# A change to a kernel

A Trainium2 kernel in Tile for eight cores. Each change is traced through the code before it is run; then its result is given, and at the end why.

## The inputs

From the reference program:

~~~python
D_MODEL = 2048
BATCH = 1
SEQ = 256
DEPTH = 1
CHUNK = 64
EPS = 1e-6
GLA_HEADS = 4
GLA_WIDTH = D_MODEL // 2
GLA_DV = GLA_WIDTH // GLA_HEADS
GLA_DK = GLA_DV // 2
GLA_QK = GLA_HEADS * GLA_DK
GLA_GATE_RANK = 16
GLA_TAU = 16.0
MLSTM_HEADS = 4
MLSTM_WIDTH = D_MODEL - GLA_WIDTH
MLSTM_DV = MLSTM_WIDTH // MLSTM_HEADS
MLSTM_DK = MLSTM_DV // 2
MLSTM_QK = MLSTM_HEADS * MLSTM_DK
CONV_WIDTH = 4
IN_SPLITS = (GLA_QK, GLA_QK, GLA_WIDTH, GLA_WIDTH, GLA_GATE_RANK,
             MLSTM_QK, MLSTM_QK, MLSTM_WIDTH, MLSTM_WIDTH, MLSTM_HEADS, MLSTM_HEADS)
IN_COLS = sum(IN_SPLITS)
PEER_HEADS = 8
N_KEYS = 128
N_EXPERTS = N_KEYS * N_KEYS
PEER_QDIM = 256
PEER_TOPK = 16
PEER_BLOCK = 128
PLE_DIM = 256
kernel_name = "hybrid_gla_mlstm_peer_ple"
_drawn_inputs = setup_float32
def setup_float32(seed: int = 0) -> dict:
    key = jax.random.key(0)
    ks = jax.random.split(key, 24)
    f32 = jnp.float32
    def nrm(k, shape, scale):
        return jax.random.normal(k, shape, f32) * scale
    def gain(k, shape):
        return 1.0 + 0.02 * jax.random.normal(k, shape, f32)
    return {
        "x": nrm(ks[0], (BATCH, SEQ, D_MODEL), 1.0),
        "p": nrm(ks[1], (DEPTH, BATCH, SEQ, PLE_DIM), 1.0),
        "norm_mix": gain(ks[2], (DEPTH, D_MODEL)),
        "w_in": nrm(ks[3], (DEPTH, D_MODEL, IN_COLS), D_MODEL ** -0.5),
        "gla_gate_up": nrm(ks[4], (DEPTH, GLA_GATE_RANK, GLA_QK), GLA_GATE_RANK ** -0.5),
        "gla_gate_bias": nrm(ks[5], (DEPTH, GLA_QK), 0.1),
        "gla_norm": gain(ks[6], (DEPTH, GLA_WIDTH)),
        "mlstm_conv_w": nrm(ks[7], (DEPTH, CONV_WIDTH, 2 * MLSTM_QK), CONV_WIDTH ** -0.5),
        "mlstm_conv_b": nrm(ks[8], (DEPTH, 2 * MLSTM_QK), 0.02),
        "mlstm_igate_bias": nrm(ks[9], (DEPTH, MLSTM_HEADS), 0.1),
        "mlstm_fgate_bias": 3.0 + 3.0 * jax.random.uniform(ks[10], (DEPTH, MLSTM_HEADS), f32),
        "mlstm_norm": gain(ks[11], (DEPTH, MLSTM_WIDTH)),
        "w_out": nrm(ks[12], (DEPTH, GLA_WIDTH + MLSTM_WIDTH, D_MODEL), (GLA_WIDTH + MLSTM_WIDTH) ** -0.5),
        "norm_ffn": gain(ks[13], (DEPTH, D_MODEL)),
        "peer_query": nrm(ks[14], (DEPTH, D_MODEL, PEER_HEADS * PEER_QDIM), D_MODEL ** -0.5),
        "peer_sub_keys": nrm(ks[15], (DEPTH, PEER_HEADS, 2, N_KEYS, PEER_QDIM // 2), (PEER_QDIM // 2) ** -0.5),
        "peer_u": nrm(ks[16], (DEPTH, N_EXPERTS, D_MODEL), D_MODEL ** -0.5),
        "peer_v": nrm(ks[17], (DEPTH, N_EXPERTS, D_MODEL), 0.5),
        "norm_ple": gain(ks[18], (DEPTH, D_MODEL)),
        "w_ple": nrm(ks[19], (DEPTH, PLE_DIM, D_MODEL), PLE_DIM ** -0.5),
        "w_ple_gate": nrm(ks[20], (DEPTH, D_MODEL, D_MODEL), D_MODEL ** -0.5),
        "norm_final": gain(ks[21], (D_MODEL,)),
    }
def setup_float32(seed=0):
    import zlib
    import numpy as np
    out = dict(_drawn_inputs(seed))
    spreads = {}
    factors = {'gla_norm': 24.06,
     'mlstm_conv_b': 3.103,
     'mlstm_igate_bias': 64.0,
     'mlstm_norm': 26.463,
     'norm_ple': 200.0,
     'norm_final': 21.194,
     'norm_ffn': 9.271}
    for name, (base, spread) in spreads.items():
        noise = np.random.default_rng([zlib.crc32(name.encode()), seed]).standard_normal(out[name].shape)
        drawn = base * np.exp(spread * noise) if base else spread * noise
        out[name] = __import__('jax').numpy.asarray(drawn.astype(out[name].dtype))
    for name, factor in factors.items():
        out[name] = (out[name] * factor).astype(out[name].dtype)
    return out
def setup_inputs():
    return {k: jnp.asarray(v).astype(jnp.bfloat16) for k, v in setup_float32(0).items()}
~~~

## The kernel

This version passes the check below. Parts that the changes do not touch are left out, as marked.

~~~python
from contextlib import ExitStack
import concourse.bass as bass
from concourse import mybir
from concourse.masks import make_identity
BF = mybir.dt.bfloat16
F32 = mybir.dt.float32
I32 = mybir.dt.int32
ACT = mybir.ActivationFunctionType
ALU = mybir.AluOpType
ALL = ("core_a", "core_b", "hbm")
GROUPS = [list(range(8))]
EPS = 1e-6
DUMP = None
def input_shard_spec():
    return {
        "w_out": (None, None, ALL),
        "norm_ffn": (None, ALL),
        "norm_ple": (None, ALL),
        "norm_final": (ALL,),
        "peer_query": (None, None, ALL),
        "peer_sub_keys": (None, ALL, None, None, None),
        "peer_u": (None, ALL, None),
# ... lines 23 to 26 left out
def kernel(tc, ins, outs):
# ... lines 28 to 32 left out
    def dump(name, ap, shape, dt):
        if DUMP is not None:
            d = nc.dram_tensor("dbg_" + name, shape, dt)
            nc.sync.dma_start(out=d.ap() if hasattr(d, "ap") and callable(d.ap) else d[:], in_=ap)
    with tc.manual_schedule(), tc.sbuf_pool(name="sb", bufs=1) as sb, tc.psum_pool(name="ps", bufs=1) as ps:
# ... lines 38 to 41 left out
        def mm(name="mm", cols=512):
            return ps.tile([128, cols], F32, name=name, tag="mm", bufs=4)
        def trp(n, parts=128):
            return ps.tile([128, n, 128], BF, name="trp", tag="tr", bufs=2)
        def rst_of(dst, ssum, scale):
            nc.scalar.activation(dst, ssum, ACT.Ln, scale=scale, bias=epsc[:dst.shape[0], :])
            nc.scalar.activation(dst, dst, ACT.Exp, scale=-0.5)
        nc.scalar.preload_act_table_set("natural_log_exp_and_others")
        vm = s1p.tile([16, 128], BF, name="vm")
        nc.scalar.dma_start(out=vm[:], in_=ins["norm_mix"][0].rearrange("(k p) -> k p", p=128))
        ident = sb.tile([128, 128], BF, name="ident")
        make_identity(nc, ident[:])
        ident_f = sb.tile([128, 128], F32, name="ident_f")
        nc.vector.tensor_copy(ident_f[:], ident[:])
        ones_bf = sb.tile([128, 128], BF, name="ones_bf")
        nc.vector.memset(ones_bf[:], 1.0)
        ones_f = sb.tile([128, 128], F32, name="ones_f")
        nc.vector.memset(ones_f[:], 1.0)
        epsc = sb.tile([128, 1], F32, name="epsc")
        nc.vector.memset(epsc[:], EPS)
        mhalf = sb.tile([128, 1], F32, name="mhalf")
        nc.vector.memset(mhalf[:], -0.5)
        x = ins["x"][0]
        xt = sx.tile([128, 2, 2048], BF, name="xt")
# ... lines 66 to 68 left out
        wq = s1p.tile([128, 16, 128], BF, name="wq")
        wk = s1p.tile([128, 16, 128], BF, name="wk")
        wv = s1p.tile([128, 16, 256], BF, name="wv")
        wg = s1p.tile([128, 16, 256], BF, name="wg")
        wl = s1p.tile([128, 16, 16], BF, name="wl")
# ... lines 74 to 81 left out
        vs = s1p.tile([10, 128], BF, name="vs")
        vn = s1p.tile([6, 128], BF, name="vn")
        brow = s1p.tile([128, 8], BF, name="brow")
        gup = s1p.tile([17, 128], BF, name="gup")
# ... lines 86 to 95 left out
        gnG = s1p.tile([128, 256], BF, name="gnG")
        gnM = s1p.tile([128, 256], BF, name="gnM")
        nc.sync.dma_start(out=gnG[:], in_=ins["gla_norm"][:, bass.ds(hd * 256, 256)].to_broadcast([128, 256]))
        nc.sync.dma_start(out=gnM[:], in_=ins["mlstm_norm"][:, bass.ds(hd * 256, 256)].to_broadcast([128, 256]))
        xs = s1p.tile([128, 2, 256], BF, name="xs")
        nc.sync.dma_start(out=xs[:], in_=x.rearrange("(a p) c -> p a c", p=128)[:, :, bass.ds(pid * 256, 256)])
        wo = sb.tile([128, 16, 256], BF, name="wo", tag="wo")
        nc.sync.dma_start(out=wo[:], in_=ins["w_out"][0].rearrange("(k p) c -> p k c", p=128))
        ptk = sb.tile([128, 2, 256], BF, name="ptk")
        nc.sync.dma_start(out=ptk[:], in_=ins["p"][0][0].rearrange("(a p) c -> p a c", p=128))
        sk = sb.tile([128, 2, 128], BF, name="sk")
        nc.sync.dma_start(out=sk[:], in_=ins["peer_sub_keys"][0][0].rearrange("a n d -> n a d"))
        wpl = sb.tile([128, 2, 256], BF, name="wpl")
        nc.sync.dma_start(out=wpl[:], in_=ins["w_ple"][0].rearrange("(k p) c -> p k c", p=128))
        NPE = 2
        ust = []
        def load_u(eng, e, lo=0, hi=2048):
            if len(ust) == e:
                ust.append(sb.tile([128, 2048], BF, name="ust", tag="ust", bufs=2))
            eng.dma_start(out=ust[e][:, lo:hi], in_=ins["peer_u"][0][e * 128:(e + 1) * 128, lo:hi])
        load_u(nc.sync, 0)
        wqy = sb.tile([128, 16, 256], BF, name="wqy")
        def load_wqy(eng, h):
            eng.dma_start(out=wqy[:, h * 8:h * 8 + 8, :], in_=ins["peer_query"][0].rearrange("(k p) c -> p k c", p=128)[:, h * 8:h * 8 + 8, :])
        load_wqy(nc.sync, 0)
        v0t = sb.tile([128, 16, 256], BF, name="v0t")
        pv = ins["peer_v"][0].rearrange("(e p) c -> p e c", p=128)
        tri = s1p.tile([128, 256], F32, name="tri")
        SC = 128.0 ** -0.5
# ... lines 125 to 127 left out
        mbig = s1p.tile([128, 256], F32, name="mbig")
# ... lines 129 to 131 left out
        io_i = sb.tile([128, 128], I32, name="io_i")
        nc.gpsimd.iota(io_i[:], [[1, 128]], base=0, channel_multiplier=0)
        io_b = sb.tile([128, 128], BF, name="io_b")
        code = sb.tile([128, 69], I32, name="code")
# ... lines 136 to 141 left out
        def warm(n, tag="sm"):
            w_ = mm("warm", 128) if tag == "mm" else ps.tile([128, 128], F32, name="warm", tag="sm", bufs=2)
            for _ in range(n):
                nc.tensor.matmul(w_[:, :], ident[:], ones_bf[:], start=True, stop=True)
        gTb = s1p.tile([32, 256], BF, name="gTb")
        nc.vector.memset(gTb[:], 1.0)
        warm(16)
        vmp = ps.tile([128, 16], BF, name="vmp", tag="sm", bufs=2)
        nc.tensor.transpose(vmp[:], vm[:], ident[:16, :16])
        vmt = sb.tile([128, 16], F32, name="vmt")
        nc.vector.tensor_copy(vmt[:], vmp[:])
        xnT = s1p.tile([128, 16, 256], BF, name="xnT")
        sst = sb.tile([128, 2], F32, name="sst")
        rst = sb.tile([128, 2], F32, name="rst")
        xsq = sx.tile([128, 2048], BF, name="xsq")
# ... lines 157 to 167 left out
        rX = s1p.tile([128, 256], F32, name="rX")
        gk_p = ps.tile([128, 2, 16], F32, name="gk_p", tag="sm", bufs=2)
        def gates_tok(tt):
            for k in range(16):
                nc.tensor.matmul(gk_p[:, tt, :], xnT[:, k, tt * 128:(tt + 1) * 128], wl[:, k, :], start=k == 0, stop=k == 15)
        qpad = s1p.tile([128, 260], BF, name="qpad")
        kpad = s1p.tile([128, 260], BF, name="kpad")
        nc.gpsimd.memset(qpad[:, 0:4], 0.0)
        nc.gpsimd.memset(kpad[:, 0:4], 0.0)
        vtp = ps.tile([128, 10], BF, name="vtp", tag="sm", bufs=2)
        nc.tensor.transpose(vtp[:], vs[:], ident[:10, :10])
        vh = s1p.tile([128, 10], F32, name="vh")
        q_p = mm("q_p", 256)
        def proj_h(p_, w, lo, hi):
            for k in range(lo, hi):
                nc.tensor.matmul(p_[:, :], w[:, k, :], xnT[:, k, :], start=k == 0, stop=k == 15)
        proj_h(q_p, wq, 0, 8)
        gates_tok(0)
        dgf = [sb.tile([128, 128], F32, name="dgf", tag="dgf", bufs=2) for _ in range(2)]
# ... lines 187 to 189 left out
        r_p = ps.tile([128, 256], F32, name="r_p", tag="sm", bufs=2)
# ... lines 191 to 193 left out
        gates_tok(1)
        proj_h(q_p, wq, 12, 16)
        gk = s1p.tile([128, 2, 16], F32, name="gk")
        nc.vector.tensor_copy(vh[:], vtp[:])
        dg = s1p.tile([128, 8, 128], BF, name="dg")
        for w in range(8):
            nc.gpsimd.tensor_scalar(dg[:, w, :], ident[:], vh[:, w:w + 1], None, ALU.mult)
        gsel = s1p.tile([128, 2, 2], F32, name="gsel")
        for c in range(2):
# ... lines 203 to 205 left out
        nc.vector.tensor_tensor(qpad[:, 4:260], q_p[:, :], rX[:], ALU.mult)
        k_p = mm("k_p", 256)
        proj_h(k_p, wk, 0, 3)
        v1 = s1p.tile([128, 2, 257], BF, name="v1")
        nc.gpsimd.memset(v1[:, :, 256:257], 1.0)
        sg = s1p.tile([128, 2, 256], F32, name="sg")
        pre = s1p.tile([128, 2, 256], F32, name="pre")
        def evac_k(k_p):
            nc.vector.tensor_tensor(kpad[:, 4:260], k_p[:, :], rX[:], ALU.mult)
        def proj_t(w, tt, name, p_=None, lo=0, hi=16):
            p_ = mm(name, 256) if p_ is None else p_
            for k in range(lo, hi):
                nc.tensor.matmul(p_[:, 0:256], xnT[:, k, tt * 128:(tt + 1) * 128], w[:, k, :], start=k == 0, stop=k == 15)
            return p_
        def evac_v(v_p, tt):
            nc.scalar.activation(v1[:, tt, 0:256], v_p[:, :], ACT.Copy, scale=rst[:, tt:tt + 1])
        def gate_pre(g_p, tt):
            nc.vector.tensor_scalar(pre[:, tt, :], g_p[:, :], rst[:, tt:tt + 1], -80.0, ALU.mult, ALU.max)
            sigm(sg[:, tt, :], pre[:, tt, :])
        def sigm(dst, src):
            nc.scalar.activation(dst, src, ACT.Exp, scale=-1.0)
            nc.scalar.activation(dst, dst, ACT.Ln, bias=1.0)
            nc.scalar.activation(dst, dst, ACT.Exp, scale=-1.0)
        y = s1p.tile([128, 2, 256], BF, name="y")
        yscr = s1p.tile([128, 256], F32, name="yscr")
        ssy = sb.tile([128, 2], F32, name="ssy")
        yT = s1p.tile([128, 2, 2, 128], BF, name="yT")
        def y_transpose(tt):
            t = ps.tile([128, 2, 128], BF, name="yt_p", tag="sm", bufs=2)
            for f in range(2):
                nc.tensor.transpose(t[:, f, :], y[:, tt, f * 128:(f + 1) * 128], ident[:])
            nc.vector.tensor_copy(yT[:, tt].rearrange("p f t -> p (f t)"), t[:].rearrange("p a t -> p (a t)"))
        h1 = sb.tile([128, 2, 2, 128], F32, name="h1")
        xg = s1p.tile([128, 2, 2, 128], F32, name="xg")
        vt = sb.tile([128, 6], F32, name="vt")
        def residual():
            t = ps.tile([128, 4, 128], BF, name="xt_p", tag="sm", bufs=2)
            for tt in range(2):
                for f in range(2):
                    nc.tensor.transpose(t[:, tt * 2 + f, :], xs[:, tt, f * 128:(f + 1) * 128], ident[:])
            vnp = ps.tile([128, 6], BF, name="vnp", tag="sm", bufs=2)
            nc.tensor.transpose(vnp[:], vn[:], ident[:6, :6])
            nc.scalar.copy(h1[:].rearrange("p a f t -> p (a f t)"), t[:].rearrange("p a t -> p (a t)"))
            nc.scalar.copy(vt[:], vnp[:])
        oy = s1p.tile([128, 2, 256], F32, name="oy")
        def residual_gain():
            nc.vector.tensor_tensor(xg[:], h1[:], vt[:, 0:2].unsqueeze(1).unsqueeze(3).to_broadcast([128, 2, 2, 128]), ALU.mult)
        UT = [sb.tile([128, 16, 256], BF, name="uta", tag="uta", bufs=4) for _ in range(NPE // 2)]
        def pe_transpose(e):
            for step in pe_transpose_steps(e):
                step()
        def pe_transpose_steps(e):
            ts = []
            def tr(h):
                ts.append(trp(8))
                for k in range(8):
                    d = h * 8 + k
                    nc.tensor.transpose(ts[h][:, k, :], ust[e][:, d * 128:(d + 1) * 128], ident[:])
            def ev(h):
                dst = UT[e // 2][:, h * 8:h * 8 + 8, (e % 2) * 128:(e % 2) * 128 + 128]
                if h == 0:
                    nc.vector.tensor_copy(dst, ts[h][:])
                else:
                    nc.scalar.copy(dst, ts[h][:])
            return [lambda: tr(0), lambda: tr(1), lambda: ev(0), lambda: ev(1)]
        def transposed(src, dst):
            t = trp(4)
            for tt in range(2):
                for f in range(2):
                    nc.tensor.transpose(t[:, tt * 2 + f, :], src[:, tt, f * 128:(f + 1) * 128], ident[:])
            nc.vector.tensor_copy(dst[:].rearrange("p a f t -> p (a f t)"), t[:].rearrange("p a t -> p (a t)"))
        p1x.close()
        with tc.If(ty < 1) as cmp:
            with tc.sbuf_pool(name="arm", bufs=1) as sa:
                gT_p = ps.tile([16, 256], F32, name="gT_p", tag="sm", bufs=2)
                for c in range(2):
                    nc.tensor.matmul(gT_p[:, c * 128:(c + 1) * 128], gk[:, c, :], dgf[c][:], start=True, stop=True)
                nc.scalar.copy(gTb[0:16, :], gT_p[:])
                proj_h(k_p, wk, 3, 7)
                z_p = mm("z_p", 256)
                nc.tensor.matmul(z_p[:, :], gup[:], gTb[0:17, :], start=True, stop=True)
                proj_h(k_p, wk, 7, 16)
                la = sa.tile([128, 256], F32, name="la")
                az = sa.tile([128, 256], F32, name="az")
# ... lines 290 to 293 left out
                b = sa.tile([128, 256], F32, name="b")
                nc.vector.tensor_tensor_scan(out=b[:], data0=la[:], data1=la[:], initial=0.0, op0=ALU.add, op1=ALU.bypass)
                b3 = b[:].rearrange("p (i l) -> p i l", l=32)
                eq = sa.tile([128, 8, 32], F32, name="eq")
# ... lines 298 to 300 left out
                dk = sa.tile([128, 1536], F32, name="dk")
                kd = sa.tile([128, 1536], BF, name="kd")
                kk = sa.tile([128, 1536], BF, name="kk")
# ... lines 304 to 312 left out
                evac_k(k_p)
                v_p = [proj_t(wv, tt, "v_p") for tt in range(2)]
                for tt in range(2):
                    evac_v(v_p[tt], tt)
                g0 = proj_t(wg, 0, "g_p", None, 0, 4)
                qd = sa.tile([128, 256], BF, name="qd")
                nc.vector.tensor_tensor(qd[:], eq[:].rearrange("p i l -> p (i l)"), qpad[:, 4:260], ALU.mult)
                nc.vector.tensor_tensor(kk[:, 0:512].rearrange("p (a n) -> p a n", a=4),
                                        kd[:, 0:512].rearrange("p (a n) -> p a n", a=4),
# ... lines 322 to 326 left out
                s0 = mm("s0", 256)
                s1 = mm("s1", 128)
                for i in range(8):
                    nc.tensor.matmul(s0[:, 32 * i:32 * i + 32], kk[:, offs[i]:offs[i] + 128], qd[:, 32 * i:32 * i + 32],
                                     start=True, stop=True)
                    if i >= 4:
                        nc.tensor.matmul(s1[:, 32 * (i - 4):32 * (i - 4) + 32], kk[:, offs[i] + 128:offs[i] + 256],
                                         qd[:, 32 * i:32 * i + 32], start=True, stop=True)
                p0 = sa.tile([128, 256], BF, name="p0")
                p1 = sa.tile([128, 128], BF, name="p1")
                nc.vector.tensor_tensor(p0[:], s0[:, :], tri[:], ALU.mult)
                nc.vector.tensor_tensor(p1[:], s1[:, :], tri[:, 0:128], ALU.mult)
                proj_t(wg, 0, "g_p", g0, 4, 12)
                op2 = mm("o_p", 512)
                op = [op2[:, 0:256], op2[:, 256:512]]
                nc.tensor.matmul(op[0], p0[:, 0:128], v1[:, 0, 0:256], start=True, stop=True)
                nc.tensor.matmul(op[1], p0[:, 128:256], v1[:, 0, 0:256], start=True, stop=False)
                nc.tensor.matmul(op[1], p1[:], v1[:, 1, 0:256], start=False, stop=True)
                proj_t(wg, 0, "g_p", g0, 12, 16)
                for tt in range(2):
                    nc.scalar.activation(yscr[:], op[tt], ACT.Square, accum_out=ssy[:, tt:tt + 1])
                rst_of(ssy[:], ssy[:], 1.0 / 256)
                gate_pre(g0, 0)
                g1 = proj_t(wg, 1, "g_p")
                def y_gain(tt):
                    nc.vector.scalar_tensor_tensor(out=oy[:, tt, :], in0=op[tt], scalar=ssy[:, tt:tt + 1],
                                                   in1=gnG[:], op0=ALU.mult, op1=ALU.mult)
                def y_silu(tt):
                    nc.vector.tensor_tensor(oy[:, tt, :], oy[:, tt, :], pre[:, tt, :], ALU.mult)
                def y_out(tt):
                    nc.vector.tensor_tensor(y[:, tt, :], oy[:, tt, :], sg[:, tt, :], ALU.mult)
# ... lines 358 to 369 left out
                y_transpose(1)
                st[2]()
                st[3]()
                warm(16)
        with cmp.Else():
            with tc.sbuf_pool(name="arm2", bufs=1) as sa:
                if_p = ps.tile([128, 512], F32, name="if_p", tag="tr", bufs=2)
# ... lines 377 to 380 left out
                proj_h(k_p, wk, 3, 16)
                lf = sa.tile([128, 256], F32, name="lf")
                af = sa.tile([128, 256], F32, name="af")
# ... lines 384 to 388 left out
                fc = sa.tile([128, 256], F32, name="fc")
                nc.vector.tensor_tensor_scan(out=fc[:], data0=lf[:], data1=lf[:], initial=0.0, op0=ALU.add, op1=ALU.bypass)
                c_p = ps.tile([128, 512], F32, name="c_p", tag="tr", bufs=2)
# ... lines 392 to 396 left out
                qkc = sa.tile([128, 512], F32, name="qkc")
# ... lines 398 to 400 left out
                ec = sa.tile([128, 512], F32, name="ec")
                sigm(ec[:], qkc[:])
                evac_v(v_p[0], 0)
                aa = sa.tile([128, 256], F32, name="aa")
                nc.vector.tensor_tensor(aa[:], if_p[:, 0:256], fc[:], ALU.subtract)
                cm = sa.tile([128, 256], F32, name="cm")
                nc.vector.tensor_tensor_scan(out=cm[:], data0=aa[:], data1=aa[:], initial=0.0, op0=ALU.max, op1=ALU.bypass)
                mrow = sa.tile([128, 256], F32, name="mrow")
                col = sa.tile([128, 4], F32, name="col")
                dscr = sa.tile([128, 2, 128], F32, name="dscr")
                wx = sa.tile([128, 384], F32, name="wx")
                nc.gpsimd.tensor_tensor(wx[:, 0:256], cm[:], mbig[:], ALU.add)
                nc.gpsimd.tensor_tensor(wx[:, 256:384], cm[:, 128:256], mbig[:, 0:128], ALU.add)
                def diag(n, src, tt):
                    nc.vector.tensor_tensor_reduce(out=dscr[:, tt, :], in0=src[:, tt * 128:(tt + 1) * 128], in1=ident[:], scale=1.0, scalar=0.0,
                                                   op0=ALU.mult, op1=ALU.add, accum_out=col[:, 2 * n + tt:2 * n + tt + 1])
# ... lines 417 to 419 left out
                qks = sa.tile([128, 512], BF, name="qks")
# ... lines 421 to 426 left out
                s0 = mm("s0", 256)
                s1 = mm("s1", 128)
                nc.tensor.matmul(s0[:, :], qks[:, 256:384], qks[:, 0:256], start=True, stop=True)
                nc.tensor.matmul(s1[:, :], qks[:, 384:512], qks[:, 128:256], start=True, stop=True)
                proj_t(wv, 1, "v_p", v_p[1], 12, 16)
                evac_v(v_p[1], 1)
                p0 = sa.tile([128, 256], BF, name="p0")
                p1 = sa.tile([128, 128], BF, name="p1")
                nc.vector.scalar_tensor_tensor(out=p0[:], in0=s0[:, :], scalar=SC, in1=wx[:, 0:256], op0=ALU.mult, op1=ALU.mult)
                nc.vector.scalar_tensor_tensor(out=p1[:], in0=s1[:, :], scalar=SC, in1=wx[:, 256:384], op0=ALU.mult, op1=ALU.mult)
                g = [ps.tile([128, 512], F32, name="g%d_p" % tt, tag="tr", bufs=2)[:, 0:256] for tt in range(2)]
                proj_t(wg, 0, "g_p", g[0], 0, 5)
                op = [mm("o_p%d" % tt, 257) for tt in range(2)]
                nc.tensor.matmul(op[0][:, :], p0[:, 0:128], v1[:, 0, :], start=True, stop=True)
# ... lines 441 to 444 left out
                dn = sa.tile([128, 2], F32, name="dn")
                dn2 = sa.tile([128, 2], F32, name="dn2")
# ... lines 447 to 460 left out
                def y_out(tt):
                    nc.vector.tensor_tensor(y[:, tt, :], oy[:, tt, :], sg[:, tt, :], ALU.mult)
# ... lines 463 to 475 left out
        HF = [128, 8, 256]
        yA = [sb.tile(HF, BF, name="yA%d" % tt) for tt in range(2)]
        hgA = sb.tile([128, 2, 8, 256], BF, name="hgA")
        sA1 = sb.tile([8, 2, 128], F32, name="sA1")
        pT = sb.tile([128, 2, 2, 128], BF, name="pT")
        ple = sb.tile([128, 2, 256], F32, name="ple")
        kT = sb.tile([128, 2, 128], BF, name="kT")
        def sender(cc):
            def bcast(i, dst, src, **kw):
                inc = cc.remote_dma_broadcast_einops(dst, src, remote_sem=cc.sems[i], **kw)
                cc.wait_inc(cc.sems[i], inc, acquire=[dst])
            return bcast
        def ssq_send(bcast, sqt, n, ssrc, i_s, dst_s):
            s_p = ps.tile([128, 128], F32, name="s_p", tag="sm", bufs=2)
            for f in range(2):
                nc.tensor.matmul(s_p[:, :n], ones_bf[:], sqt[:, f, :n], start=f == 0, stop=f == 1)
            nc.scalar.copy(ssrc, s_p[0:1, :n])
            bcast(i_s, dst_s, ssrc, repeat="R p f -> S (R p) f")
        def gain_send(bcast, acc, gcol, base, hg, i_h, dst_h):
            for f in range(2):
                nc.vector.scalar_tensor_tensor(out=hg[:, f], in0=acc[:, f], scalar=vt[:, gcol + f:gcol + f + 1], in1=base[:, f],
                                               op0=ALU.mult, op1=ALU.add)
            bcast(i_h, dst_h, hg.rearrange("p f t -> p (f t)"), repeat="R p f -> S p R f")
        def squares(h, n):
            sqt = sb.tile([128, 2, 128], BF, name="sqt", tag="sqt", bufs=3)
            nc.scalar.activation(sqt[:, :, :n], h, ACT.Square)
            return sqt
        with tc.collective(replica_groups=GROUPS, shared_outs=[yA[0][:], yA[1][:], hgA[:], sA1[:]], sems=6) as cc:
# ... lines 504 to 510 left out
            hg = s1p.tile([128, 2, 2, 128], BF, name="hg")
            ss1 = sb.tile([1, 2, 128], F32, name="ss1")
# ... lines 513 to 527 left out
            warm(12)
            wgt = sb.tile([128, 16, 256], BF, name="wo", tag="wo")
            pg = ins["w_ple_gate"][0].rearrange("(k p) c -> p k c", p=128)
            qqs = []
            def query(tt, mid=None):
                qq = mm("qq", 256)
                for a in range(2):
                    if a and mid:
                        mid()
                    for k in range(16):
                        nc.tensor.matmul(qq[:, a * 128:(a + 1) * 128], wqy[:, k, a * 128:(a + 1) * 128],
                                         hgA[:, tt, k // 2, (k % 2) * 128:(k % 2) * 128 + 128], start=k == 0, stop=k == 15)
                qqs.append(qq)
            query(0, lambda: ssq_send(bcast, sq[1], 128, ss1[:, 1, :], 5, sA1[:, 1, :]))
            pe_transpose(1)
# ... lines 543 to 545 left out
        def dma_transposes(lo, hi):
            for e in range(lo, hi, 2):
                if e < 8:
                    UT.append(sb.tile([128, 16, 256], BF, name="uta", tag="uta", bufs=4))
                else:
                    UT.append(s2.tile([128, 16, 256], BF, name="utb", tag="utb", bufs=4))
                nc.sync.dma_start_transpose(out=UT[e // 2][:], in_=ins["peer_u"][0][e * 128:(e + 2) * 128, :])
        dma_transposes(NPE, 10)
        nc.sync.dma_start(out=v0t[:, 0:8, :], in_=pv[:, 0:8, 0:256])
        def hgk(k):
            return hgA[:, :, k // 2, (k % 2) * 128:(k % 2) * 128 + 128]
        rB = s2.tile([128, 256], F32, name="rB")
        qhi = s2.tile([128, 2, 2, 128], BF, name="qhi")
        qlo = s2.tile([128, 2, 2, 128], BF, name="qlo")
        qf = s2.tile([128, 2, 2, 128], F32, name="qf")
        Ga = s2.tile([128, 16, 256], BF, name="Ga")
        L = s2.tile([128, 2, 48], BF, name="L")
        LT = s2.tile([16, 3, 256], BF, name="LT")
        query(1)
        t = trp(2)
        for a in range(2):
            nc.tensor.transpose(t[:, a, :], sk[:, a, :], ident[:])
        nc.vector.tensor_copy(kT[:].rearrange("p a n -> p (a n)"), t[:].rearrange("p a n -> p (a n)"))
        nc.vector.tensor_copy(io_b[:], io_i[:])
        rb_p = ps.tile([128, 256], F32, name="rb_p", tag="sm", bufs=2)
        nc.tensor.matmul(rb_p[:, :], ones_f[0:8, :], sA1[:].rearrange("r a t -> r (a t)"), start=True, stop=True)
        rst_of(rB[:], rb_p[:, :], 1.0 / 2048)
        for tt in range(2):
            rb2 = rB[:, tt * 128:(tt + 1) * 128].unsqueeze(1).to_broadcast([128, 2, 128])
            nc.vector.tensor_tensor(qf[:, tt], qqs[tt][:, :].rearrange("p (a t) -> p a t", a=2), rb2, ALU.mult)
            nc.scalar.copy(qhi[:, tt], qf[:, tt])
        for tt in range(2):
            nc.vector.tensor_tensor(qlo[:, tt], qf[:, tt], qhi[:, tt], ALU.subtract)
        def scores(tt):
            sc_p = ps.tile([128, 256], F32, name="sc_p", tag="sm", bufs=2)
            for a in range(2):
                for n, qx in enumerate((qhi, qlo)):
                    nc.tensor.matmul(sc_p[:, a * 128:(a + 1) * 128], qx[:, tt, a, :], kT[:, a, :], start=n == 0, stop=n == 1)
            return sc_p
        def routing(tt, sc_p):
            sp = s2.tile([128, 2, 128], F32, name="sp", tag="sp", bufs=2)
            tv = s2.tile([128, 2, 16], F32, name="tv", tag="tv", bufs=2)
            for a in range(2):
                yield nc.vector.scalar_tensor_tensor(
                    out=sp[:, a, :].bitcast(I32), in0=sc_p[:, a * 128:(a + 1) * 128].bitcast(I32), scalar=-128,
                    in1=io_i[:], op0=ALU.bitwise_and, op1=ALU.bitwise_or)
            for a in range(2):
                yield nc.vector.max(tv[:, a, 0:8], sp[:, a, :])
            for a in range(2):
                yield nc.vector.match_replace(sp[:, a, :], tv[:, a, 0:8], sp[:, a, :], -3e38)
            for a in range(2):
                yield nc.vector.max(tv[:, a, 8:16], sp[:, a, :])
            cand = s2.tile([128, 69], F32, name="cand", tag="cand", bufs=2)
            for (o, a0, na, nb) in ((0, 0, 2, 16), (32, 2, 3, 5), (47, 5, 11, 2)):
                yield nc.vector.tensor_tensor(cand[:, o:o + na * nb].rearrange("p (a b) -> p a b", a=na),
                                              tv[:, 0, a0:a0 + na].unsqueeze(2).to_broadcast([128, na, nb]),
                                              tv[:, 1, 0:nb].unsqueeze(1).to_broadcast([128, na, nb]), ALU.add)
            yield nc.vector.scalar_tensor_tensor(out=cand[:].bitcast(I32), in0=cand[:].bitcast(I32), scalar=-256,
                                                 in1=code[:], op0=ALU.bitwise_and, op1=ALU.bitwise_or)
            ki = s2.tile([128, 2, 16], I32, name="ki", tag="ki", bufs=2)
            top = s2.tile([128, 16], F32, name="top", tag="top", bufs=2)
            yield nc.vector.max(top[:, 0:8], cand[:])
            yield nc.vector.match_replace(cand[:], top[:, 0:8], cand[:], -3e38)
            yield nc.vector.max(top[:, 8:16], cand[:])
            nm = s2.tile([128, 1], F32, name="nm", tag="nm", bufs=2)
            yield nc.vector.tensor_scalar(nm[:], top[:, 0:1], -1.0, None, ALU.mult)
            ex = s2.tile([128, 16], F32, name="ex", tag="ex", bufs=2)
            zs = s2.tile([128, 1], F32, name="zs", tag="zs", bufs=2)
            nc.scalar.activation(ex[:], top[:], ACT.Exp, bias=nm[:], accum_out=zs[:])
            yield nc.vector.tensor_scalar(ki[:], tv[:].bitcast(I32), 127, None, ALU.bitwise_and)
            ab = s2.tile([128, 2, 16], I32, name="ab", tag="ab", bufs=2)
            yield nc.vector.tensor_scalar(ab[:, 0, :], top[:].bitcast(I32), 4, 15, ALU.logical_shift_right, ALU.bitwise_and)
            yield nc.vector.tensor_scalar(ab[:, 1, :], top[:].bitcast(I32), 15, None, ALU.bitwise_and)
            oh = s2.tile([128, 2, 16, 16], F32, name="oh", tag="oh", bufs=2)
            for a in range(2):
                yield nc.vector.tensor_tensor(oh[:, a], ab[:, a, :].unsqueeze(2).to_broadcast([128, 16, 16]),
                                              io_i[:, 0:16].unsqueeze(1).to_broadcast([128, 16, 16]), ALU.is_equal)
            if tt:
                kf = s2.tile([128, 2, 16], F32, name="kf")
                nc.vector.tensor_copy(kf[:], ki[:])
                yield None
                yield nc.gpsimd.tensor_tensor(oh[:], oh[:], kf[:].unsqueeze(2).to_broadcast([128, 2, 16, 16]), ALU.mult)
            else:
                for a in range(2):
                    yield nc.vector.tensor_tensor(oh[:, a], oh[:, a], ki[:, a, :].unsqueeze(1).to_broadcast([128, 16, 16]), ALU.mult)
            with nc.allow_low_precision("small integers"):
                nc.vector.tensor_reduce(L[:, tt, 0:32], oh[:].rearrange("p a s r -> p (a s) r"), axis=mybir.AxisListType.X, op=ALU.add)
            yield nc.vector.reciprocal(zs[:], zs[:])
            yield nc.vector.tensor_scalar(L[:, tt, 32:48], ex[:], zs[:], None, ALU.mult)
        def l_transpose(tt):
            lt_p = ps.tile([16, 3, 128], BF, name="lt_p", tag="sm", bufs=2)
            for v in range(3):
                nc.tensor.transpose(lt_p[:, v, :], L[:, tt, v * 16:(v + 1) * 16], ident[:])
            nc.vector.tensor_copy(LT[:, :, tt * 128:(tt + 1) * 128], lt_p[:])
        a_ps = {}
        def act_mm(e):
            a_ps[e] = mm("a_p", 256)
            for k in range(16):
                nc.tensor.matmul(a_ps[e][:, :].rearrange("p (a t) -> p a t", a=2), UT[e // 2][:, k, (e % 2) * 128:(e % 2) * 128 + 128],
                                 hgk(k), start=k == 0, stop=k == 15)
        def act_evac(e):
            nc.vector.tensor_tensor(Ga[:, e, :], a_ps[e][:, :], rB[:], ALU.mult)
        def act_gelu(e):
            nc.scalar.activation(Ga[:, e, :], Ga[:, e, :], ACT.Gelu_apprx_tanh)
        act_mm(0)
        pair = [routing(tt, scores(tt)) for tt in range(2)]
        def route(n):
            for _ in range(n):
                for r in pair:
                    next(r, None)
        act_evac(0)
        route(6)
        act_mm(1)
        act_evac(1)
        route(4)
        act_mm(2)
        route(6)
        act_mm(3)
        act_evac(2)
        route(20)
        act_mm(4)
        act_mm(5)
        for tt in range(2):
            l_transpose(tt)
        act_evac(3)
        act_evac(4)
        vv, vld = [v0t], []
        def load_v(eng, c, h, after=9):
            if len(vv) == c:
                if c < 5:
                    vv.append(sb.tile([128, 16, 256], BF, name="uta", tag="uta", bufs=4))
                else:
                    vv.append(s2.tile([128, 16, 256], BF, name="utb", tag="utb", bufs=4))
            ld = eng.dma_start(out=vv[c][:, h * 8:h * 8 + 8, :], in_=pv[:, h * 8:h * 8 + 8, c * 256:(c + 1) * 256])
            if len(vld) >= after and after < 9:
                tc.add_manual_dep(ld.ins, vld[-after].ins.name, mybir.DependencyInfo(mybir.DependencyClass.Sync, mybir.DependencyReason.DATA),
                                  reason="keeps the DMA queue short for the exchanges")
            vld.append(ld)
        transposed(ptk, pT)
        act_mm(6)
        lsA = sb.tile([128, 3, 32], BF, name="lsA")
# ... lines 687 to 692 left out
        for tt in range(2):
            pl_p = ps.tile([128, 2, 128], F32, name="pl_p", tag="sm", bufs=2)
# ... lines 695 to 702 left out
        WD = s2.tile([128, 128, 32], BF, name="WD", tag="big8", bufs=1)
        def onehots(g4):
            ohA = s2.tile([128, 4, 128], BF, name="ohA", tag="ohA", bufs=3)
            ohB = s2.tile([128, 4, 128], BF, name="ohB", tag="ohB", bufs=3)
            sl = slice(g4 * 4, g4 * 4 + 4)
            nc.vector.tensor_tensor(ohA[:], lsA[:, 0, sl].unsqueeze(2).to_broadcast([128, 4, 128]),
                                    io_b[:].unsqueeze(1).to_broadcast([128, 4, 128]), ALU.is_equal)
            for q in range(4):
                eng = nc.gpsimd if g4 % 2 and q < 3 else nc.vector
                t = g4 * 4 + q
                eng.tensor_scalar(ohB[:, q, :], io_b[:], lsA[:, 1, t:t + 1], lsA[:, 2, t:t + 1], ALU.is_equal, ALU.mult)
            return ohA, ohB
        def dense_w(g4, oh):
            w_p = ps.tile([128, 512], F32, name="w_p", tag="tr", bufs=2)
            for q in range(4):
                nc.tensor.matmul(w_p[:, q * 128:(q + 1) * 128], oh[1][:, q, :], oh[0][:, q, :], start=True, stop=True)
            nc.scalar.copy(WD[:, :, g4 * 4:g4 * 4 + 4].rearrange("p i q -> p q i"), w_p[:, :].rearrange("p (q i) -> p q i", q=4))
# ... lines 720 to 732 left out
        hpA = [sb.tile([128, 8, 256], BF, name="ust", tag="ust", bufs=2) for _ in range(2)]
        WA = sb.tile([128, 8, 512], BF, name="WA")
        sA2 = sb.tile([8, 256], F32, name="sA2")
        sA3 = sb.tile([8, 256], F32, name="sA3")
        with tc.collective(replica_groups=GROUPS, sems=16,
# ... lines 738 to 747 left out
            for h in range(2):
                nc.sync.dma_start(out=wgt[:, h * 8:h * 8 + 8, :], in_=pg[:, h * 8:h * 8 + 8, :])
            def weigh(tt, lo, hi):
                ge = Ga[:, lo:hi, tt * 128:(tt + 1) * 128].rearrange("p e (r t) -> p e r t", r=4)
                we = WA[:, tt * 4:tt * 4 + 4, lo * 32:hi * 32].rearrange("p r (e t) -> p e r t", e=hi - lo)
                nc.vector.tensor_tensor(ge, ge, we, ALU.mult)
# ... lines 754 to 766 left out
            TG = [(0, 128), (128, 80), (208, 48)]
            LAST = 2
            def part_of(buf, off, n):
                return buf[:].rearrange("p r f -> p (r f)")[:, off:off + 16 * n].rearrange("p (r f) -> p r f", r=8)
# ... lines 771 to 775 left out
            part = [s2.tile([128, 8, 2, n], BF, name="part%d" % g) for g, (t0, n) in enumerate(TG)]
            hp = [s2.tile([128, 2, n], BF, name="hp%d" % g) for g, (t0, n) in enumerate(TG)]
            ss2 = sb.tile([1, 256], F32, name="ss2")
            ss3 = sb.tile([1, 256], F32, name="ss3")
            h1v = [h1[:, 0], h1[:, 1, :, 0:80], h1[:, 1, :, 80:128]]
            dgv = s2.tile([128, 2, 128], BF, name="dgv")
            for f in range(2):
                nc.gpsimd.tensor_scalar(dgv[:, f], ident[:], vt[:, 4 + f:5 + f], None, ALU.mult)
            h1g = s2.tile([128, 2, 208], F32, name="h1g")
            for g in range(2):
                t0, n = TG[g]
                for f in range(2):
                    nc.gpsimd.tensor_scalar(h1g[:, f, t0:t0 + n], h1v[g][:, f], vt[:, 2 + f:3 + f], None, ALU.mult)
            def v_chunks(g, lo, hi):
                t0, n = TG[g]
                for c in range(lo, hi):
                    f_p = ps.tile([128, 2, n], F32, name="f_p", tag="mm", bufs=4)
                    for f in range(2):
                        for e in range(16):
                            nc.tensor.matmul(f_p[:, f, :], vv[c][:, e, f * 128:(f + 1) * 128], Ga[:, e, t0:t0 + n],
                                             start=e == 0, stop=e == 15)
                    if c % 2:
                        nc.vector.tensor_copy(part[g][:, c], f_p[:])
                    else:
                        nc.scalar.copy(part[g][:, c], f_p[:])
                if hi == 8:
                    bcast(1 + g, fA[g], part[g][:].rearrange("p c f t -> p c (f t)"), rearrange="R p S f -> S p R f")
            h2p, sqs, col, rB2, gt, h3g = {}, {}, {}, {}, {}, {}
            rp, rps = {}, {}
            def reduce_h1(g):
# ... lines 806 to 808 left out
                else:
                    r_p = ps.tile([128, 2, n], F32, name="rs_p", tag="sm", bufs=2)
# ... lines 811 to 817 left out
            def reduce(g):
# ... lines 819 to 821 left out
                sqs[g] = sb.tile([128, 2, 128], BF, name="sqt", tag="sqt", bufs=3)
                h2p[g] = s2.tile([128, 2, n], F32, name="h2p_%d" % g)
# ... lines 824 to 836 left out
            def reduce_tail(g):
                t0, n = TG[g]
                if g == LAST:
                    for f in range(2):
                        nc.vector.tensor_tensor(h2p[g][:, f], rp[g][f][:], ple[:, f, t0:t0 + n], ALU.add)
                else:
                    nc.vector.tensor_tensor(h2p[g][:], rps[g], h1v[g], ALU.add)
                    nc.scalar.activation(sqs[g][:, :, :n], h2p[g][:], ACT.Square)
                    nc.vector.tensor_tensor(h2p[g][:], h2p[g][:], ple[:, :, t0:t0 + n], ALU.add)
            def send_ssq2(g):
                t0, n = TG[g]
                ssq_send(bcast, sqs[g], n, ss2[:, t0:t0 + n], 7 + g, sA2[:, t0:t0 + n])
            def column(src, g, name):
                t0, n = TG[g]
                c_p = ps.tile([n, 1], F32, name=name, tag="sm", bufs=2)
                nc.tensor.matmul(c_p[:, :], src[:, t0:t0 + n], ones_f[0:8, 0:1], start=True, stop=True)
                cl = s2.tile([n, 1], F32, name="col", tag="col", bufs=6)
                nc.vector.tensor_scalar(cl[:], c_p[:], 1.0 / 2048, EPS, ALU.mult, ALU.add)
                nc.gpsimd.tensor_tensor(cl[:], cl[:], mhalf[0:n, :], ALU.pow)
                return cl
            def gate_mm(g, lo, hi):
                t0, n = TG[g]
                if lo == 0:
                    gt[g] = ps.tile([128, 2, n], F32, name="gt_p", tag="tr", bufs=2)
                for i in range(lo, hi):
                    f, k = i // 16, i % 16
                    nc.tensor.matmul(gt[g][:, f, :], wgt[:, k, f * 128:(f + 1) * 128],
                                     hA[g][:, k // 2, (k % 2) * n:(k % 2) * n + n], start=k == 0, stop=k == 15)
            def gate_col(g):
                col[g] = column(sA2, g, "c2_p")
            diag = {}
            def gate_diag(g):
                t0, n = TG[g]
                diag[g] = sb.tile([n, n], F32, name="dgf2", tag="dgf2", bufs=2)
                nc.vector.tensor_scalar(diag[g][:], ident[0:n, 0:n], col[g][:, 0:1], None, ALU.mult)
            def gate_row(g):
                t0, n = TG[g]
                rB2[g] = ps.tile([128, n], F32, name="r2_p", tag="sm", bufs=2)
                nc.tensor.matmul(rB2[g][:, :], ones_f[0:n, :], diag[g][:], start=True, stop=True)
            def gate_apply(g):
                t0, n = TG[g]
                h3 = h3g[g] = s2.tile([128, 2, n], BF, name="h3_%d" % g)
                sqs[g] = sb.tile([128, 2, 128], BF, name="sqt", tag="sqt", bufs=3)
                gs = [s2.tile([128, n], F32, name="gs", tag="gs", bufs=4) for _ in range(2)]
                rBs = s2.tile([128, n], F32, name="rBs", tag="rBs", bufs=2)
# ... lines 882 to 890 left out
            def final_send(g):
                t0, n = TG[g]
                t = ps.tile([n, 2, 128], F32, name="o_p", tag="tr", bufs=2)
                for f in range(2):
                    nc.tensor.matmul(t[:, f, :], h3g[g][:, f, :], dgv[:, f, :], start=True, stop=True)
                osl = s2.tile([n, 256], BF, name="osl", tag="osl", bufs=2)
                nc.vector.tensor_copy(osl[:], t[:].rearrange("p a c -> p (a c)"))
                bcast(10 + g, oA[g], osl[:], repeat="R p f -> S p R f")
                ssq_send(bcast, sqs[g], n, ss3[:, t0:t0 + n], 13 + g, sA3[:, t0:t0 + n])
            rc = {}
            def final_rstd(g):
                t0, n = TG[g]
                if g < LAST:
                    rc[g] = column(sA3, g, "c3_p")
                else:
                    c_p = ps.tile([n, 1], F32, name="c4_p", tag="sm", bufs=2)
                    nc.tensor.matmul(c_p[:, :], sA3[:, t0:t0 + n], ones_f[0:8, 0:1], start=True, stop=True)
                    rc[g] = s2.tile([n, 1], F32, name="col", tag="col", bufs=6)
                    rst_of(rc[g][:], c_p[:], 1.0 / 2048)
            def store(g):
                t0, n = TG[g]
                of = s2.tile([n, 8, 256], BF, name="of", tag="of", bufs=2)
                o_v = out[0, t0:t0 + n, :].rearrange("t (r c) -> t r c", r=8)
                if g == LAST:
                    nc.vector.tensor_scalar(of[:, 0:6], oA[g][:, 0:6, :], rc[g][:], None, ALU.mult)
                    nc.scalar.activation(of[:, 6:8], oA[g][:, 6:8, :], ACT.Copy, scale=rc[g][:])
                else:
                    nc.vector.tensor_scalar(of[:], oA[g], rc[g][:], None, ALU.mult)
                nc.sync.dma_start(out=o_v, in_=of[:])
# ... lines 920 to 971 left out
~~~

## The check

Each version is built for the chip and then run in the instruction-level simulator with its race detector on. The run must end, and the outputs must be finite and agree with the reference within bounds. A version can fail by a data race, a semaphore race, a deadlock, NaN or inf, wrong values, a read of memory that it has not written, or a refusal by the build. The simulator fills memory that was never written with NaN and refuses most reads of bytes that still belong to an earlier tile. Tile gives a tile its slot at its first write; tiles of one tag take their slots in the order in which the code first writes them, while other ready work may be reordered; a deadlock over slots is found when the kernel is built.

## Change 1, to the kernel above

~~~diff
--- before.py
+++ after.py
@@ -203,13 +203,14 @@
             nc.vector.scalar_tensor_tensor(out=gsel[:, c, :], in0=gk_p[:, c, bass.ds(hd + 8, 2, 4)], scalar=rst[:, c:c + 1],
                                            in1=brow[:, bass.ds(hd, 2, 4)], op0=ALU.mult, op1=ALU.add)
         nc.vector.tensor_copy(gk[:], gk_p[:])
-        nc.vector.tensor_tensor(qpad[:, 4:260], q_p[:, :], rX[:], ALU.mult)
         k_p = mm("k_p", 256)
         proj_h(k_p, wk, 0, 3)
         v1 = s1p.tile([128, 2, 257], BF, name="v1")
         nc.gpsimd.memset(v1[:, :, 256:257], 1.0)
         sg = s1p.tile([128, 2, 256], F32, name="sg")
         pre = s1p.tile([128, 2, 256], F32, name="pre")
+        def evac_q():
+            nc.vector.tensor_tensor(qpad[:, 4:260], q_p[:, :], rX[:], ALU.mult)
         def evac_k(k_p):
             nc.vector.tensor_tensor(kpad[:, 4:260], k_p[:, :], rX[:], ALU.mult)
         def proj_t(w, tt, name, p_=None, lo=0, hi=16):
@@ -281,6 +282,7 @@
                 for c in range(2):
                     nc.tensor.matmul(gT_p[:, c * 128:(c + 1) * 128], gk[:, c, :], dgf[c][:], start=True, stop=True)
                 nc.scalar.copy(gTb[0:16, :], gT_p[:])
+                evac_q()
                 proj_h(k_p, wk, 3, 7)
                 z_p = mm("z_p", 256)
                 nc.tensor.matmul(z_p[:, :], gup[:], gTb[0:17, :], start=True, stop=True)
@@ -314,7 +316,8 @@
                 v_p = [proj_t(wv, tt, "v_p") for tt in range(2)]
                 for tt in range(2):
                     evac_v(v_p[tt], tt)
-                g0 = proj_t(wg, 0, "g_p", None, 0, 4)
+                g0 = ps.tile([128, 512], F32, name="g0_p", tag="tr", bufs=2)[:, 0:256]
+                proj_t(wg, 0, "g_p", g0, 0, 4)
                 qd = sa.tile([128, 256], BF, name="qd")
                 nc.vector.tensor_tensor(qd[:], eq[:].rearrange("p i l -> p (i l)"), qpad[:, 4:260], ALU.mult)
                 nc.vector.tensor_tensor(kk[:, 0:512].rearrange("p (a n) -> p a n", a=4),
@@ -324,8 +327,8 @@
                     nc.vector.tensor_tensor(kk[:, o0:o0 + 512].rearrange("p (a n) -> p a n", a=2),
                                             kd[:, o0:o0 + 512].rearrange("p (a n) -> p a n", a=2),
                                             kpad[:, 4:260].unsqueeze(1).to_broadcast([128, 2, 256]), ALU.mult)
-                s0 = mm("s0", 256)
-                s1 = mm("s1", 128)
+                s_ = mm("s_p", 384)
+                s0, s1 = s_[:, 0:256], s_[:, 256:384]
                 for i in range(8):
                     nc.tensor.matmul(s0[:, 32 * i:32 * i + 32], kk[:, offs[i]:offs[i] + 128], qd[:, 32 * i:32 * i + 32],
                                      start=True, stop=True)
@@ -347,7 +350,8 @@
                     nc.scalar.activation(yscr[:], op[tt], ACT.Square, accum_out=ssy[:, tt:tt + 1])
                 rst_of(ssy[:], ssy[:], 1.0 / 256)
                 gate_pre(g0, 0)
-                g1 = proj_t(wg, 1, "g_p")
+                g1 = ps.tile([128, 512], F32, name="g1_p", tag="tr", bufs=2)[:, 0:256]
+                proj_t(wg, 1, "g_p", g1)
                 def y_gain(tt):
                     nc.vector.scalar_tensor_tensor(out=oy[:, tt, :], in0=op[tt], scalar=ssy[:, tt:tt + 1],
                                                    in1=gnG[:], op0=ALU.mult, op1=ALU.mult)
@@ -378,6 +382,7 @@
                     for c in range(2):
                         o_ = if_p[:, j * 256 + c * 128:j * 256 + c * 128 + 128]
                         nc.tensor.matmul(o_, gsel[:, c, j:j + 1].to_broadcast([128, 128]), ident_f[:], start=True, stop=True)
+                evac_q()
                 proj_h(k_p, wk, 3, 16)
                 lf = sa.tile([128, 256], F32, name="lf")
                 af = sa.tile([128, 256], F32, name="af")
@@ -424,8 +429,8 @@
                 nc.scalar.activation(wx[:, 0:256], wx[:, 0:256], ACT.Exp, scale=-1.0, bias=col[:, 0:1])
                 nc.scalar.activation(wx[:, 256:384], wx[:, 256:384], ACT.Exp, scale=-1.0, bias=col[:, 1:2])
                 nc.scalar.activation(col[:, 2:4], col[:, 2:4], ACT.Exp, scale=-1.0)
-                s0 = mm("s0", 256)
-                s1 = mm("s1", 128)
+                s_ = mm("s_p", 384)
+                s0, s1 = s_[:, 0:256], s_[:, 256:384]
                 nc.tensor.matmul(s0[:, :], qks[:, 256:384], qks[:, 0:256], start=True, stop=True)
                 nc.tensor.matmul(s1[:, :], qks[:, 384:512], qks[:, 128:256], start=True, stop=True)
                 proj_t(wv, 1, "v_p", v_p[1], 12, 16)
@@ -525,7 +530,14 @@
                     load_u(nc.gpsimd, 1, 1024, 2048)
                 nc.vector.tensor_tensor(h1[:, tt], h1[:, tt], m2, ALU.add)
                 sq[tt] = squares(h1[:, tt], 128)
-            warm(12)
+            st = pe_transpose_steps(1)
+            st[0]()
+            t = ps.tile([128, 2, 128], BF, name="kt_p", tag="sm", bufs=2)
+            for a in range(2):
+                nc.tensor.transpose(t[:, a, :], sk[:, a, :], ident[:])
+            nc.vector.tensor_copy(kT[:].rearrange("p a n -> p (a n)"), t[:].rearrange("p a n -> p (a n)"))
+            st[2]()
+            warm(6)
             wgt = sb.tile([128, 16, 256], BF, name="wo", tag="wo")
             pg = ins["w_ple_gate"][0].rearrange("(k p) c -> p k c", p=128)
             qqs = []
@@ -539,7 +551,8 @@
                                          hgA[:, tt, k // 2, (k % 2) * 128:(k % 2) * 128 + 128], start=k == 0, stop=k == 15)
                 qqs.append(qq)
             query(0, lambda: ssq_send(bcast, sq[1], 128, ss1[:, 1, :], 5, sA1[:, 1, :]))
-            pe_transpose(1)
+            st[1]()
+            st[3]()
         ph1.close()
         ph2 = ExitStack()
         s2 = ph2.enter_context(tc.sbuf_pool(name="s2", bufs=1, reuse_waits="tile"))
@@ -562,10 +575,6 @@
         L = s2.tile([128, 2, 48], BF, name="L")
         LT = s2.tile([16, 3, 256], BF, name="LT")
         query(1)
-        t = trp(2)
-        for a in range(2):
-            nc.tensor.transpose(t[:, a, :], sk[:, a, :], ident[:])
-        nc.vector.tensor_copy(kT[:].rearrange("p a n -> p (a n)"), t[:].rearrange("p a n -> p (a n)"))
         nc.vector.tensor_copy(io_b[:], io_i[:])
         rb_p = ps.tile([128, 256], F32, name="rb_p", tag="sm", bufs=2)
         nc.tensor.matmul(rb_p[:, :], ones_f[0:8, :], sA1[:].rearrange("r a t -> r (a t)"), start=True, stop=True)
@@ -638,9 +647,10 @@
                 nc.tensor.transpose(lt_p[:, v, :], L[:, tt, v * 16:(v + 1) * 16], ident[:])
             nc.vector.tensor_copy(LT[:, :, tt * 128:(tt + 1) * 128], lt_p[:])
         a_ps = {}
-        def act_mm(e):
-            a_ps[e] = mm("a_p", 256)
-            for k in range(16):
+        def act_mm(e, lo=0, hi=16):
+            if lo == 0:
+                a_ps[e] = mm("a_p", 256)
+            for k in range(lo, hi):
                 nc.tensor.matmul(a_ps[e][:, :].rearrange("p (a t) -> p a t", a=2), UT[e // 2][:, k, (e % 2) * 128:(e % 2) * 128 + 128],
                                  hgk(k), start=k == 0, stop=k == 15)
         def act_evac(e):
@@ -648,6 +658,7 @@
         def act_gelu(e):
             nc.scalar.activation(Ga[:, e, :], Ga[:, e, :], ACT.Gelu_apprx_tanh)
         act_mm(0)
+        act_mm(1, 0, 4)
         pair = [routing(tt, scores(tt)) for tt in range(2)]
         def route(n):
             for _ in range(n):
@@ -655,7 +666,7 @@
                     next(r, None)
         act_evac(0)
         route(6)
-        act_mm(1)
+        act_mm(1, 4, 16)
         act_evac(1)
         route(4)
         act_mm(2)
@@ -789,6 +800,16 @@
             def v_chunks(g, lo, hi):
                 t0, n = TG[g]
                 for c in range(lo, hi):
+                    if (g, c) == (0, 0):
+                        f_ps = [mm("f_p", n) for _ in range(2)]
+                        for e0, e1 in ((0, 14), (14, 16)):
+                            for f in range(2):
+                                for e in range(e0, e1):
+                                    nc.tensor.matmul(f_ps[f][:, :], vv[c][:, e, f * 128:(f + 1) * 128], Ga[:, e, t0:t0 + n],
+                                                     start=e == 0, stop=e == 15)
+                        nc.vector.tensor_copy(part[g][:, c, 0], f_ps[0][:, :])
+                        nc.scalar.copy(part[g][:, c, 1], f_ps[1][:, :])
+                        continue
                     f_p = ps.tile([128, 2, n], F32, name="f_p", tag="mm", bufs=4)
                     for f in range(2):
                         for e in range(16):
~~~

### Trace

1. The hunks, in order.
 - a: the write of `qpad[:, 4:260]` from `q_p` (tag mm) becomes `evac_q()`.
 - b: the GLA arm calls `evac_q()` before `proj_h(k_p, wk, 3, 7)`.
 - c: `g0` moves from tag mm to tag tr, a 512-column F32 tile sliced to 256.
 - d: GLA `s0` and `s1` become slices of one 384-column mm tile.
 - e: `g1` moves to tag tr.
 - f: the Else arm calls `evac_q()`.
 - g: Else `s0`/`s1` are merged as in d.
 - h: in the first collective, `warm(12)` becomes step 0 of `pe_transpose_steps(1)`, the `kT` transposes in a tag sm tile, step 2 and `warm(6)`.
 - i: `pe_transpose(1)` becomes `st[1]` and `st[3]`.
 - j: the old `kT` block goes.
 - k: `act_mm` takes `lo, hi`; expert block 1 is split 0–4 and 4–16.
 - l: `v_chunks(0, 0)` uses two mm tiles and splits e at 14.

2. `evac_q`, hunks a, b and f. Does anything read `qpad[:, 4:260]` before its write? The printed reader in the GLA arm is `qd`, whose `qpad[:, 4:260]` operand comes after the call. In the Else arm the call sits before `proj_h(k_p, wk, 3, 16)`, and the printed convolution buffers `c_p` and `qkc` come later; the exact lines 392 to 396 and 398 to 400 are left out. Every core runs one of the two arms and both contain the call, so no core leaves `qpad` unwritten. Columns 0 to 3 are still zeroed by the untouched memset. The operands `q_p` (PSUM), `rX` and `qpad` are in `ps` and `s1p`. `p1x.close()` precedes the arms, but `hg` is still allocated after them from `s1p`, the pool of `rX` and `qpad`, so that pool is still open. One PSUM tensor input on the Vector engine is legal.

3. mm slots with `q_p` held longer, GLA arm, four slots. First writes run `q_p`, `k_p`, `z_p`, `v_p[0]`, `v_p[1]`, `s_p`, `o_p`. The first four fill the slots. `v_p[1]` needs a release: `evac_q` is written before it and depends only on `q_p` and `rX`, so slot 0 returns. `s_p` can take the bank of `k_p` after `evac_k(k_p)`, also earlier in the code, and `o_p` follows with `z_p` or `v_p[0]`, evacuated earlier. Before the change `g0`, `s0`, `s1` and `g1` also queued here, so demand falls by three tiles. In the Else arm, `evac_q` precedes the printed `s_p` and the two `o_p` tiles. No circular wait shows.

4. `g0` and `g1` in tag tr, two slots, GLA arm. `g0` is 512 F32 columns, 2048 bytes, one bank; `proj_t` indexes `p_[:, 0:256]` on the slice, legal, as the Else arm's `g[0]` is used. The accumulation of `g0` is opened at k = 0 with start, continued at 4–12 and 12–16, and closed at k = 15; nothing else writes that bank between. `g1` takes the other tr slot. Then the `st` steps need two more tr tiles. The first can take the bank of `g0`, whose last reader `gate_pre(g0, 0)` precedes `g1`. The second needs the last reader of `g1`. Could the second transpose be written before that read, so that it waits for a slot that a later instruction frees? Lines 358 to 369, which hold `st[0]`, `st[1]` and that read, are left out. The printed tail ends with `y_transpose(1)`, `st[2]()`, `st[3]()`, and `y_transpose(1)` needs `sg` from `g1`, so the read of `g1` precedes that tail. Whether it also precedes `st[1]` is not shown; this remains open.

5. Merged scores, GLA. `s_` is 384 × 4 = 1536 bytes, inside one 2048-byte bank. For i = 0, only `s0[:, 0:32]` is written; for i = 4, `s0[:, 128:160]` and `s1[:, 0:32]`, that is tile columns 256 to 287; for i = 7, `s0[:, 224:256]` and columns 352 to 383. Does one start wipe another group? Each matmul has both start and stop, and the Trainium skill's PSUM page says that `first_mm` clears bits, not data. No later matmul accumulates in these columns, so the values stay.

6. Bank collision on the merged tile. In the Else arm, `p0` is computed from `s0` while `s1` might still be written in the same bank. The Trainium skill's PSUM page makes such a meeting an error even at disjoint columns. Tile orders any same-bank pair of two engines within one tensor, and both slices belong to `s_`. The `s1` matmul is traced before the `p0` read, so the read waits for it. That is the line that closes it, and the GLA loop has the same form: all twelve matmuls precede the `p0` read.

7. Transposes in the collective. `st[0]` appends `ts[0]` and reads `ust[1][:, 0:1024]`; `st[2]` is `ev(0)`, reading `ts[0]`; `st[1]` appends `ts[1]`, so `ts[h]` with h = 1 exists; `st[3]` copies it. The list order st0, st2, st1, st3 keeps every index valid. `ust[1]` exists by then, since `load_u(nc.gpsimd, 1, 1024, 2048)` precedes; the load of the lower half is left out, and its data dependency would be tracked. The two evictions write `UT[0][:, 0:8, 128:256]` and `UT[0][:, 8:16, 128:256]`, as before.

8. `kT`. `sk` is loaded far above and its two slices are [128, 128] BF, transposed into a BF PSUM tile of 512 bytes per partition, even unit-stride runs. The one copy fills all of `kT` before `scores` reads it. `kt_p` frees its sm slot by the copy before `warm(6)` and the `s_p` inside `query(0)`. `kT` was allocated in `sb`, so `ph1.close()` does not touch it. The new PE work needs only local data and stands before the reads of the exchanged `hgA`, so no cross-core wait is added.

9. `act_mm(1, 0, 4)`. mm holds `qq`, `qq`, `a_p` 0 and `a_p` 1: four banks exactly. Both `qq` are read by `qf` earlier. Trip k = 0 starts, k = 3 leaves the group open; `scores` writes an sm bank, not this one, so no `first_mm` clears its bits; k = 4 through 15 continue and k = 15 stops before `act_evac(1)`. `a_ps[1]` is set at `lo == 0` only, so the second call keeps the tile. The later blocks use the defaults.

10. `v_chunks(0, 0)`, n = 128. `f_ps[0]` and `f_ps[1]` are separate banks. Order: f0 e 0–13, f1 e 0–13, f0 e 14–15, f1 e 14–15; start at e = 0, stop at 15, one open group per bank. The copies write `part[0][:, 0, 0]` and `part[0][:, 0, 1]`, each [128, 128], covering what the single copy covered. The `continue` skips only the old body; the broadcast test on `hi == 8` is outside the loop. Two mm slots are needed together out of four.

11. Weighing. The arithmetic is unchanged, every moved write precedes its printed readers, and bank sharing is closed by the per-tensor ordering. The riskiest new access is the Vector read of `s0` beside the write of `s1` in one bank, closed by `s0, s1 = s_[:, 0:256], s_[:, 256:384]` being one tensor. The residual doubt is a slot deadlock in tag tr over `g1`, decided by unprinted lines. The forecast is a pass.

Verdict before the run: it passes the check (chance of passing: 80 in 100).

### Result

The version passed the check.

## Why change 1 passed

A near version deadlocked:

~~~text
concourse.bass_interp.DeadlockException: Deadlock detected!
Tile s1_495 (needed by I-501, InstMatmult from kernel.py::335) is waiting for a slot of tag 'mm' of pool 'ps' (bufs=4); all of that tag's slots are held by g_p_484, k_p_369, q_p_297, s0_494.
If the tiles on a line above must be live at the same time, raise bufs= for their tag or give some of them another tag.
Core 0, ins I-502, InstMatmult from kernel.py::332 deadlocked waiting for instruction I-501, InstMatmult from kernel.py::335 to start in instruction I-502
Core 0, ins I-503, InstMatmult from kernel.py::335 deadlocked waiting for instruction I-502, InstMatmult from kernel.py::332 to start in instruction I-503
[cut]
~~~

From that version to this one:

~~~diff
--- before.py
+++ after.py
@@ -317,5 +317,6 @@
                 for tt in range(2):
                     evac_v(v_p[tt], tt)
-                g0 = proj_t(wg, 0, "g_p", None, 0, 4)
+                g0 = ps.tile([128, 512], F32, name="g0_p", tag="tr", bufs=2)[:, 0:256]
+                proj_t(wg, 0, "g_p", g0, 0, 4)
                 qd = sa.tile([128, 256], BF, name="qd")
                 nc.vector.tensor_tensor(qd[:], eq[:].rearrange("p i l -> p (i l)"), qpad[:, 4:260], ALU.mult)
@@ -327,6 +328,6 @@
                                             kd[:, o0:o0 + 512].rearrange("p (a n) -> p a n", a=2),
                                             kpad[:, 4:260].unsqueeze(1).to_broadcast([128, 2, 256]), ALU.mult)
-                s0 = mm("s0", 256)
-                s1 = mm("s1", 128)
+                s_ = mm("s_p", 384)
+                s0, s1 = s_[:, 0:256], s_[:, 256:384]
                 for i in range(8):
                     nc.tensor.matmul(s0[:, 32 * i:32 * i + 32], kk[:, offs[i]:offs[i] + 128], qd[:, 32 * i:32 * i + 32],
@@ -350,5 +351,6 @@
                 rst_of(ssy[:], ssy[:], 1.0 / 256)
                 gate_pre(g0, 0)
-                g1 = proj_t(wg, 1, "g_p")
+                g1 = ps.tile([128, 512], F32, name="g1_p", tag="tr", bufs=2)[:, 0:256]
+                proj_t(wg, 1, "g_p", g1)
                 def y_gain(tt):
                     nc.vector.scalar_tensor_tensor(out=oy[:, tt, :], in0=op[tt], scalar=ssy[:, tt:tt + 1],
@@ -428,6 +430,6 @@
                 nc.scalar.activation(wx[:, 256:384], wx[:, 256:384], ACT.Exp, scale=-1.0, bias=col[:, 1:2])
                 nc.scalar.activation(col[:, 2:4], col[:, 2:4], ACT.Exp, scale=-1.0)
-                s0 = mm("s0", 256)
-                s1 = mm("s1", 128)
+                s_ = mm("s_p", 384)
+                s0, s1 = s_[:, 0:256], s_[:, 256:384]
                 nc.tensor.matmul(s0[:, :], qks[:, 256:384], qks[:, 0:256], start=True, stop=True)
                 nc.tensor.matmul(s1[:, :], qks[:, 384:512], qks[:, 128:256], start=True, stop=True)
~~~

The place most likely to break is the count of `mm` slots in the GLA arm, four in all. `q_p` was formerly read once, before the arms. Now `evac_q()` stands in both arms, and `k_p` is used in both by `proj_h`. A tile written before the If and used inside it keeps its slot until the If ends, so during the first arm both stay held. The message shows the holding; that the use inside the If causes it is inferred from the code. Two slots therefore remain for `z_p`, `v_p`, the scores and `o_p`.

In the near version `g0` sat in `mm` and lives until `gate_pre(g0, 0)`, after the score matmuls. With `s0` that fills four: the message lists `g_p_484`, `k_p_369`, `q_p_297`, `s0_494`, and `s1_495` waits. `s0` is freed by the read for `p0`, which comes after the `s1` writes in the loop, so nothing frees a slot.

Here `g0` has tag `tr` and `s0, s1 = s_[:, 0:256], s_[:, 256:384]` needs one slot. Holders at the scores are `q_p`, `k_p` and `s_`; `op2` takes the fourth. Either edit alone appears to clear this wait; not run. Before change 1 `q_p` was free by then, so `k_p`, `g0`, `s0` and `s1` fitted.

On a chip. No chip run of this version is shown, and a pass in the simulator leaves that open.

The trace in hindsight. The forecast was right. Step 3 decided it, but its release argument is false. "so slot 0 returns" is wrong: `q_p` stays held in the GLA arm because it is written before the If and used inside it. "`s_p` can take the bank of `k_p`" is wrong too: `k_p_369` was still held at the scores. Two slots circulate, not four. Its count that demand falls by three tiles is correct (ten to seven), and two of those three, `g0` and one score tile, are what freed the count at the scores; `g1` comes later. Step 11 put the slot doubt in tag `tr` and missed the tight count in `mm`. Step 4 rested on left-out lines; the pass settles its `g1` doubt as no deadlock. Step 2's convolution and step 7's lower-half load also leaned on left-out lines.

To carry over. When the last read of a PSUM tile is moved from before an If into its arms, count that tile as holding its slot until the If ends, then recount the tag's live tiles in each arm.
